# A change to a kernel

A Trainium2 kernel in Tile for eight cores. Each change is traced through the code before it is run; then its result is given, and at the end why.

## The inputs

From the reference program:

~~~python
D_MODEL = 1024
BATCH = 1
SEQ = 512
DEPTH = 2
HEAD_DIM = 64
MIX_WIDTH = D_MODEL
FOURIER_WIDTH = MIX_WIDTH // 2
N_HEADS = (MIX_WIDTH - FOURIER_WIDTH) // HEAD_DIM
N_KV_HEADS = 2
KV_GROUP = N_HEADS // N_KV_HEADS
WINDOW = 128
BLOCK = 128
ROPE_THETA = 10000.0
D_FF = 2816
CONV_WIDTH = 3
EPS = 1e-6
Q_COLS = N_HEADS * HEAD_DIM
KV_COLS = N_KV_HEADS * HEAD_DIM
IN_COLS = FOURIER_WIDTH + Q_COLS + 2 * KV_COLS
kernel_name = "hybrid_fourier_swa_convffn_encoder"
_drawn_inputs = setup_float32
def setup_float32(seed: int = 0) -> dict:
    key = jax.random.key(0)
    ks = jax.random.split(key, 16)
    f32 = jnp.float32
    res_scale = (2.0 * DEPTH) ** -0.5
    def nrm(k, shape, scale):
        return jax.random.normal(k, shape, f32) * scale
    return {
        "x": nrm(ks[0], (BATCH, SEQ, D_MODEL), 1.0),
        "norm1": 1.0 + nrm(ks[1], (DEPTH, D_MODEL), 0.02),
        "w_in": nrm(ks[2], (DEPTH, D_MODEL, IN_COLS), D_MODEL ** -0.5),
        "w_fourier": nrm(ks[3], (DEPTH, FOURIER_WIDTH, FOURIER_WIDTH), FOURIER_WIDTH ** -0.5),
        "b_fourier": nrm(ks[4], (DEPTH, FOURIER_WIDTH), 0.02),
        "q_norm": 1.0 + nrm(ks[5], (DEPTH, HEAD_DIM), 0.02),
        "k_norm": 1.0 + nrm(ks[6], (DEPTH, HEAD_DIM), 0.02),
        "sink": nrm(ks[7], (DEPTH, N_HEADS), 0.5),
        "g_fourier_out": 1.0 + nrm(ks[8], (DEPTH, FOURIER_WIDTH), 0.02),
        "g_attn_out": 1.0 + nrm(ks[9], (DEPTH, Q_COLS), 0.02),
        "w_o": nrm(ks[10], (DEPTH, MIX_WIDTH, D_MODEL), MIX_WIDTH ** -0.5 * res_scale),
        "norm2": 1.0 + nrm(ks[11], (DEPTH, D_MODEL), 0.02),
        "w_up": nrm(ks[12], (DEPTH, D_MODEL, 2 * D_FF), D_MODEL ** -0.5),
        "conv_w": nrm(ks[13], (DEPTH, CONV_WIDTH, 2 * D_FF), CONV_WIDTH ** -0.5),
        "conv_b": nrm(ks[14], (DEPTH, 2 * D_FF), 0.02),
        "w_down": nrm(ks[15], (DEPTH, D_FF, D_MODEL), D_FF ** -0.5 * res_scale),
    }
def setup_float32(seed=0):
    import zlib
    import numpy as np
    out = dict(_drawn_inputs(seed))
    spreads = {}
    factors = {'norm1': 3.169,
     'b_fourier': 3.3,
     'q_norm': 6.724,
     'k_norm': 7.362,
     'sink': 8.0,
     'g_fourier_out': 6.714,
     'g_attn_out': 5.834,
     'norm2': 5.515,
     'conv_b': 5.217}
    for name, (base, spread) in spreads.items():
        noise = np.random.default_rng([zlib.crc32(name.encode()), seed]).standard_normal(out[name].shape)
        drawn = base * np.exp(spread * noise) if base else spread * noise
        out[name] = __import__('jax').numpy.asarray(drawn.astype(out[name].dtype))
    for name, factor in factors.items():
        out[name] = (out[name] * factor).astype(out[name].dtype)
    return out
def setup_inputs():
    return {k: jnp.asarray(v).astype(jnp.bfloat16) for k, v in setup_float32(0).items()}
~~~

## The kernel

This version passes the check below.

~~~python
import numpy as np
import ml_dtypes
import concourse.bass as bass
from concourse import mybir
BF = mybir.dt.bfloat16
HF = mybir.dt.float16
F32 = mybir.dt.float32
I32 = mybir.dt.int32
ACTF = mybir.ActivationFunctionType
ALU = mybir.AluOpType
ALL = ("core_a", "core_b", "hbm")
GROUPS = [list(range(8))]
NEG = -60000.0
def input_shard_spec():
    return {"w_down": (None, ALL, None)}
def _tok(r, f):
    return 32 * r + f if f < 32 else 256 + 32 * r + (f - 32)
def _consts():
    bf = ml_dtypes.bfloat16
    n = 512
    own = np.array([[_tok(r, f) for f in range(64)] for r in range(8)])
    gtok = np.array([[[_tok(r, 4 * p + g) for g in range(4)] for p in range(16)] for r in range(8)]).reshape(128, 4)
    idx = np.arange(n)
    ang = 2.0 * np.pi * ((idx[:, None] * idx[None, :]) % n) / n
    C = np.cos(ang) / np.sqrt(n)
    S = np.sin(ang) / np.sqrt(n)
    dft = np.stack([C, -S], 0).reshape(2, 4, 128, n).transpose(2, 0, 1, 3)
    seq = np.zeros((8, 128, 4, 2, 64), np.float32)
    for r in range(8):
        seq[r, :, :, 0, :] = C[gtok][:, :, own[r]]
        seq[r, :, :, 1, :] = S[gtok][:, :, own[r]]
    d = 64
    inv = 1.0 / (10000.0 ** (np.arange(0, d, 2, dtype=np.float32) / d))
    a = own[:, None, :].astype(np.float32) * inv[None, :, None]
    cos = np.cos(a)
    sin = np.sin(a)
    cos64 = np.concatenate([cos, cos], 1)
    sin64 = np.concatenate([-sin, sin], 1)
    rope = np.stack([np.concatenate([cos64, cos64], 1), np.concatenate([sin64, sin64], 1)], 2)
    natural = own.reshape(-1)
    maskT = np.where(np.abs(own[:, :, None] - natural[None, None, :]) <= 128, 0.0, NEG)
    perm = np.zeros((128, 128))
    for i in range(128):
        j = i + 32 if (i % 64) < 32 else i - 32
        perm[j, i] = 1.0
    blk = np.zeros((128, 128))
    blk[:64, :64] = 1.0 / 64
    blk[64:, 64:] = 1.0 / 64
    eye = np.eye(128)
    dup = np.zeros((128, 128))
    swp = np.zeros((128, 128))
    for i in range(128):
        dup[i % 64, i] = 1.0
        swp[(i % 64 + 32) % 64, i] = 1.0
    mats = np.stack([eye, perm, blk, dup, swp], 1)
    selw = np.zeros((128, 136), np.float32)
    bck = np.zeros((8, 4, 128), np.float32)
    for hh in range(2):
        selw[64 * hh:64 * hh + 64, 8 + hh] = 1.0 / 64
        for j in range(4):
            bck[2 * j + hh, j, 64 * hh:64 * hh + 64] = 1.0
    return {
        "dft": dft.reshape(128, -1).astype(bf),
        "seq": seq.reshape(8 * 128, 512).astype(bf),
        "rope": rope.reshape(8 * 128, 128).astype(np.float32),
        "maskT": maskT.reshape(8 * 64, 512).astype(np.float16),
        "mats": mats.reshape(128, -1).astype(bf),
        "selw": selw.astype(np.float16),
        "bck": bck.reshape(8, -1).astype(np.float16),
    }
def kernel(tc, ins, outs):
    nc = tc.nc
    K = {k: nc.inline_tensor(v, name="cst_" + k) for k, v in _consts().items()}
    out = outs[0]
    pid = nc.sync.partition_id()
    from contextlib import ExitStack
    with ExitStack() as st:
        cp = st.enter_context(tc.sbuf_pool(name="const", bufs=1))
        wp = st.enter_context(tc.sbuf_pool(name="wts", bufs=1))
        ap = st.enter_context(tc.sbuf_pool(name="act", bufs=1))
        tp = st.enter_context(tc.sbuf_pool(name="tmp", bufs=1))
        tq = st.enter_context(tc.sbuf_pool(name="tmp2", bufs=2))
        pools = {t: st.enter_context(tc.psum_pool(name="ps" + t, bufs=n)) for t, n in (("a", 2), ("t", 4), ("b", 1), ("s", 1))}
        def ct(shape, dt, name):
            return cp.tile(shape, dt, name=name)
        dma = nc.sync.dma_start
        mats = ct([128, 5, 128], BF, "mats")
        nc.scalar.dma_start(out=mats[:].rearrange("p a b -> p (a b)"), in_=K["mats"][:, :])
        eye, perm, blk64, dupm, swpm = [mats[:, i, :] for i in range(5)]
        cmat = ct([128, 4, 128], BF, "cmat")
        one1k, one512, one1, epsm = [cmat[:, i, :] for i in range(4)]
        hi = float(ml_dtypes.bfloat16(1e-6))
        for ap_, v in ((one1k, 1.0 / 1024), (epsm, 0.0), (epsm[0:1], hi), (epsm[32:33], 1e-6 - hi),
                       (one512, 1.0 / 512), (one1, 1.0)):
            nc.vector.memset(ap_, v)
        prow1 = ct([16, 128], BF, "prow1")
        nc.scalar.dma_start(out=prow1[:], in_=ins["norm1"][:, :].rearrange("l (k p) -> (l k) p", p=128))
        xr = ct([64, 1024], BF, "xr")
        x2d = ins["x"][0]
        for h in range(2):
            dma(out=xr[32 * h:32 * h + 32, :], in_=x2d[bass.ds(pid * 32 + 256 * h, 32), :])
        prow2 = ct([16, 128], BF, "prow2")
        prow = ct([128, 128], BF, "prow")
        nc.gpsimd.memset(prow[:], 0.0)
        W = [{}, {}]
        for l in range(2):
            W[l]["up"] = wp.tile([128, 8, 2, 352], BF, name=f"wup{l}")
            W[l]["dn"] = wp.tile([128, 3, 1024], BF, name=f"wdn{l}")
        def load_in(l, parts):
            wi = ins["w_in"][l].rearrange("(k p) c -> p k c", p=128)
            res = []
            for nm in parts:
                lo, n = {"kv": (1024, 256), "u": (0, 512), "q": (512, 512)}[nm]
                W[l][nm] = wp.tile([128, 8, n], BF, name="w" + nm)
                for c in range(0, n, 256 if nm == "u" else n):
                    d = 256 if nm == "u" else n
                    res.append(dma(out=W[l][nm][:, :, c:c + d], in_=wi[:, :, lo + c:lo + c + d]))
            return res
        bfp = [ct([128, 512], BF, f"bfp{l}") for l in range(2)]
        for l in range(2):
            nc.gpsimd.memset(bfp[l][:], 0.0)
        def load_f(l):
            W[l]["f"] = wp.tile([128, 4, 512], BF, name="wf")
            return [dma(out=W[l]["f"][:], in_=ins["w_fourier"][l].rearrange("(k p) c -> p k c", p=128)),
                    dma(out=bfp[l][0:1, :], in_=ins["b_fourier"][l:l + 1, :])]
        def load_o(l):
            W[l]["of"] = wp.tile([128, 4, 1024], BF, name="wof")
            W[l]["oa"] = wp.tile([128, 4, 1024], BF, name="woa")
            return [dma(out=W[l]["of"][:], in_=ins["w_o"][l, 0:512, :].rearrange("(k p) c -> p k c", p=128))] + [
                dma(out=W[l]["oa"][64 * hh:64 * hh + 64],
                    in_=ins["w_o"][l, 512 + 256 * hh:768 + 256 * hh, :].rearrange("(i d) c -> d i c", d=64))
                for hh in range(2)]
        def load_up(l, gvs=(0, 1)):
            wu_ = ins["w_up"][l].rearrange("(k p) f -> p k f", p=128)
            return [dma(out=W[l]["up"][:, :, gv, :], in_=wu_[:, :, bass.ds(pid * 352 + 2816 * gv, 352)]) for gv in gvs]
        def load_dn(l):
            wd_ = ins["w_down"][l]
            return [dma(out=W[l]["dn"][:, 0:2, :], in_=wd_[0:256, :].rearrange("(j p) c -> p j c", p=128)),
                    dma(out=W[l]["dn"][0:96, 2, :], in_=wd_[256:352, :])]
        load_in(0, ["kv"])
        prowq = ct([4, 64], BF, "prowq")
        dma(out=prowq[0:2, :], in_=ins["q_norm"][:, :])
        dma(out=prowq[2:4, :], in_=ins["k_norm"][:, :])
        rope = ct([128, 2, 64], F32, "rope")
        dma(out=rope[:].rearrange("p a b -> p (a b)"), in_=K["rope"][bass.ds(pid * 128, 128), :])
        load_in(0, ["u", "q"])
        selw = ct([128, 136], HF, "selw")
        dma(out=selw[:], in_=K["selw"][:, :])
        bck = ct([128, 4, 128], HF, "bck")
        nc.gpsimd.memset(bck[:], 0.0)
        dma(out=bck[0:8].rearrange("p a b -> p (a b)"), in_=K["bck"][:, :])
        seq = ct([128, 4, 128], BF, "seq")
        dma(out=seq[:].rearrange("p a b -> p (a b)"), in_=K["seq"][bass.ds(pid * 128, 128), :])
        kkt = ct([128, 2, 2, 512], HF, "kkt")
        kk = [[kkt[:, l, hh, :] for hh in range(2)] for l in range(2)]
        qq = ct([128, 2, 4, 64], HF, "qq")
        def load_mask(l):
            return [dma(out=kkt[o, l, hh, :], in_=K["maskT"][bass.ds(pid * 64, 64), :])
                    for hh, o in ((0, slice(64, 128)), (1, slice(0, 64)))]
        load_mask(0)
        sinkb = ct([128, 16], BF, "sinkb")
        sk = ins["sink"].tensor if hasattr(ins["sink"], "tensor") else ins["sink"]
        dma(out=sinkb[:], in_=bass.AP(tensor=sk, offset=0, ap=[[0, 128], [1, 16]]))
        dft = [ct([128, 2, 4, 256], BF, f"dft{e}") for e in range(2)]
        crow = ct([8, 2, 352], BF, "crow")
        def load_rest():
            r = [dma(out=dft[e][:], in_=K["dft"][:, :].rearrange("p (a b c) -> p a b c", a=2, b=4)[:, :, :, 256 * e:256 * e + 256])
                 for e in range(2)]
            r += load_f(0)
            r.append(dma(out=prow[32:40, :], in_=ins["g_fourier_out"][:, :].rearrange("l (k p) -> (l k) p", p=128)))
            for l in range(2):
                for hh in range(2):
                    r.append(dma(out=prow[40 + 4 * l:44 + 4 * l, 64 * hh:64 * hh + 64],
                                 in_=ins["g_attn_out"][l, 256 * hh:256 * hh + 256].rearrange("(i d) -> i d", d=64)))
            r += load_o(0)
            r.append(dma(out=prow2[:], in_=ins["norm2"][:, :].rearrange("l (k p) -> (l k) p", p=128)))
            r.append(dma(out=crow[0:6], in_=ins["conv_w"][:, :, :].rearrange("l t (g c) -> (l t) g c", g=2)[:, :, bass.ds(pid * 352, 352)]))
            r.append(dma(out=crow[6:8], in_=ins["conv_b"][:, :].rearrange("l (g c) -> l g c", g=2)[:, :, bass.ds(pid * 352, 352)]))
            return r + load_up(0) + load_dn(0)
        ones64 = ct([128, 64], BF, "ones64")
        nc.vector.memset(ones64[:], 1.0)
        dum = ct([128, 4], F32, "dum")
        selb_eye = ct([128, 128], HF, "eyh")
        nc.gpsimd.tensor_copy(selb_eye[:], eye)
        for hh, o in ((0, slice(64, 128)), (1, slice(0, 64))):
            nc.gpsimd.tensor_scalar(qq[o, hh], eye[o, o].unsqueeze(1).to_broadcast([64, 4, 64]), -NEG, None, ALU.mult)
        def psum(shape, dt=F32, tag="a"):
            return pools[tag].tile(shape, dt, name="p" + tag, tag=tag)
        def warm(n, tag="t"):
            pw = psum([128, 512], F32, tag)
            for _ in range(n):
                nc.tensor.matmul(pw[:], eye, mats[:, 0:4, :], start=True, stop=True)
        def gate(d):
            tc.add_manual_dep(d.ins, cc.last_trigger.ins.name,
                              mybir.DependencyInfo(mybir.DependencyClass.Sync, mybir.DependencyReason.DATA),
                              reason="bulk load after the send")
        st.enter_context(tc.manual_schedule(engines={mybir.EngineType.PE, mybir.EngineType.Activation}))
        nc.scalar.activation(dum[:, 2:3], ones64[:, 0:1], ACTF.Sqrt)
        xT = ap.tile([128, 8, 64], F32, name="xT0")
        pn_ = psum([128, 16], BF, "s")
        nc.tensor.transpose(pn_[:], prow1[:], eye[0:16, 0:16])
        par1 = ct([128, 16], F32, "par1")
        nc.scalar.copy(par1[:], pn_[:])
        for e in range(2):
            pt = psum([128, 4, 64], BF)
            for k in range(4):
                nc.tensor.transpose(pt[:, k, :], xr[:, 512 * e + 128 * k:512 * e + 128 * k + 128], eye[0:64, 0:64])
            nc.vector.tensor_copy(xT[:, 4 * e:4 * e + 4], pt[:])
        sinkf = ct([128, 8], F32, "sinkf")
        nsink = ct([128, 8], F32, "nsink")
        par = ct([128, 128], F32, "par")
        cpar = ct([128, 6, 8], F32, "cpar")
        ctab = ct([128, 2, 2, 2, 64], F32, "ctab")
        def params_qk():
            parq = ct([64, 4], BF, "parq")
            pp_ = psum([64, 4], BF, "t")
            nc.tensor.transpose(pp_[:], prowq[:], eye[0:4, 0:4])
            nc.vector.tensor_copy(parq[:], pp_[:])
            warm(2)
            pq_ = psum([128, 2, 4], F32, "t")
            for a_ in range(2):
                nc.tensor.matmul(pq_[:, a_, :], (dupm, swpm)[a_][0:64, :], parq[:], start=True, stop=True)
            gq = ct([128, 2, 4], F32, "gq")
            nc.vector.tensor_copy(gq[:], pq_[:])
            for l in range(2):
                for qi in (1, 0):
                    for cs in range(2):
                        nc.gpsimd.tensor_scalar(ctab[:, l, qi, cs, :], rope[:, cs, :],
                                                gq[:, cs, 2 * qi + l:2 * qi + l + 1],
                                                0.125 if qi == 0 else 1.0, ALU.mult, ALU.mult)
        def params_sink():
            for i2 in range(2):
                hs = slice(64 * i2, 64 * i2 + 64)
                src = sinkb[hs].rearrange("p (c i) -> p i c", i=2)[:, i2]
                nc.vector.tensor_copy(sinkf[hs], src)
                nc.vector.tensor_scalar(nsink[hs], src, -1.0, None, ALU.mult)
        def params_rest():
            pp_ = psum([128, 128], BF, "t")
            nc.tensor.transpose(pp_[:], prow[:], eye)
            nc.vector.tensor_copy(par[:], pp_[:])
        par2 = ct([128, 16], F32, "par2")
        def params_norm2():
            pp_ = psum([128, 16], BF, "t")
            nc.tensor.transpose(pp_[:], prow2[:], eye[0:16, 0:16])
            nc.vector.tensor_copy(par2[:], pp_[:])
        def params_conv():
            pc_ = psum([128, 6, 8], BF, "t")
            for gv in range(2):
                for j in range(3):
                    sz = 128 if j < 2 else 96
                    nc.tensor.transpose(pc_[0:sz, 3 * gv + j, :], crow[:, gv, 128 * j:128 * j + sz], eye[0:8, 0:8])
            cv_, pv_ = [t_[:].rearrange("p (g j) c -> p g j c", g=2) for t_ in (cpar, pc_)]
            nc.scalar.copy(cv_[:, :, 0:2], pv_[:, :, 0:2])
            nc.scalar.copy(cv_[0:96, :, 2], pv_[0:96, :, 2])
        def newton(pss, out_dt, name):
            v = tp.tile([128, 64], F32, name="nv_" + name)
            y = tp.tile([128, 64], F32, name="ny_" + name)
            z = tp.tile([128, 64], out_dt, name="nz_" + name)
            t = tp.tile([128, 64], F32, name="nt_" + name)
            V = nc.vector
            V.tensor_scalar(y[:].bitcast(I32), pss.bitcast(I32), -0.5, 1597463007.0, ALU.mult, ALU.add)
            for it in range(2):
                V.tensor_tensor(t[:], y[:], y[:], ALU.mult)
                V.scalar_tensor_tensor(t[:], t[:], -0.5, pss, ALU.mult, ALU.mult)
                V.scalar_tensor_tensor((z if it else y)[:], t[:], 1.5, y[:], ALU.add, ALU.mult)
            return z
        def root(pss, out_dt, name):
            rt = tp.tile([128, 64], F32, name="rt_" + name)
            nc.scalar.activation(rt[:], pss, ACTF.Sqrt)
            z = tp.tile([128, 64], out_dt, name="rz_" + name)
            with nc.allow_low_precision(reason="the factor is a matmul operand"):
                nc.vector.reciprocal(z[:], rt[:])
            return z
        def norm(src, nk, ones, g, hname, rs_fn=root, nwarm=0, after=None, each=None, parts=None, pre=None, dve=False):
            sq = tp.tile([128, nk, 64], BF, name="sq" + str(nk))
            if dve:
                yc = tp.tile([128, nk, 64], HF, name="yc")
                nc.vector.tensor_copy(yc[:], src)
                src = yc[:]
            xg = tp.tile([128, nk, 64], F32, name="xg" + str(nk))
            pss = psum([128, 64], F32, "s")
            nc.tensor.matmul(pss[:], epsm, ones64[:], start=True, stop=False)
            for k0, k1 in parts or ([(0, 4)] if nk == 4 else [(0, 4), (4, 8)]):
                sl, hk = slice(k0, k1), k1 - k0
                if dve:
                    nc.vector.tensor_tensor(sq[:, sl], src[:, sl], src[:, sl], ALU.mult)
                else:
                    nc.scalar.activation(sq[:, sl], src[:, sl], ACTF.Square)
                (nc.gpsimd if nk == 8 else nc.vector).tensor_tensor(xg[:, sl], src[:, sl], g[:, sl].unsqueeze(2).to_broadcast([128, hk, 64]), ALU.mult)
                for k in range(k0, k1):
                    nc.tensor.matmul(pss[:], ones, sq[:, k, :], start=False, stop=(k == nk - 1))
            if pre:
                pre()
            if nwarm:
                warm(nwarm)
            rs = rs_fn(pss[:], F32, "n")
            if after:
                after()
            h = ap.tile([128, nk, 64], HF, name=hname)
            hk = nk // 2
            for e in range(2):
                sl = slice(hk * e, hk * e + hk)
                nc.vector.tensor_tensor(h[:, sl], xg[:, sl], rs[:].unsqueeze(1).to_broadcast([128, hk, 64]), ALU.mult)
                if each:
                    each(e, h[:, sl])
            return h
        def dummy(f, col):
            nc.scalar.activation(dum[:, col:col + 1], ones64[:, 0:1], f)
        uvs = [ap.tile([64, 642], BF, name=f"uvs{l}") for l in range(2)]
        uvg = [ap.tile([128, 4, 642], BF, name=f"uvg{l}") for l in range(2)]
        ks = [ap.tile([128, 64], HF, name=f"ks{l}") for l in range(2)]
        hg = [ap.tile([128, 2, 8, 4, 64], HF, name=f"hg{l}") for l in range(2)]
        dp = [ap.tile([128, 8, 4, 64], BF, name=f"dp{e}") for e in range(2)]
        dg = [ap.tile([128, 2, 8, 256], BF, name=f"dg{l}") for l in range(2)]
        og = [dg[0][0:64].rearrange("p e r c -> p (e r c)"), hg[0][0:64].rearrange("p e r k c -> p (e r k c)").bitcast(BF)]
        og = [o.rearrange("p (r c) -> p r c", r=8) for o in og]
        shared = [t for l in range(2) for t in (uvg[l][:], kk[l][0][0:64], kk[l][1][64:128], hg[l][:], dg[l][:])]
        cc = st.enter_context(tc.collective(replica_groups=GROUPS, shared_outs=shared, sems=20))
        semi = iter(cc.sems)
        def bcast(dst, src, **kw):
            s = next(semi)
            inc = cc.remote_dma_broadcast_einops(dst, src, remote_sem=s, **kw)
            cc.wait_inc(s, inc, acquire=[dst])
        for l in range(2):
            w = W[l]
            uv65 = uvs[l][:, 512:642].rearrange("t (h c) -> t h c", h=2)
            nc.gpsimd.memset(uv65[:, :, 64:65], 1.0)
            h = norm(xT[:], 8, one1k, par1[:, 8 * l:8 * l + 8], "h1", nwarm=4 * l, parts=[(0, 4), (4, 6), (6, 8)] if l else None,
                     pre=None if l else params_qk)
            def rotate(psx, n, qi, sumw):
                kb = tp.tile([128, n, 64], HF, name=f"kb{n}")
                sq = tp.tile([128, n, 64], HF, name=f"sqk{n}")
                nc.scalar.activation(sq[:], psx[:], ACTF.Square)
                nc.scalar.copy(kb[:], psx[:])
                t1 = tp.tile([128, n, 64], F32, name=f"t1_{n}")
                t2 = tp.tile([128, n, 64], F32, name=f"t2_{n}")
                cb = [ctab[:, l, qi, cs, :].unsqueeze(1).to_broadcast([128, n, 64]) for cs in range(2)]
                nc.vector.tensor_tensor(t1[:], kb[:], cb[0], ALU.mult)
                def sums():
                    pss = psum([128, 64], F32, "s")
                    nc.tensor.matmul(pss[:], epsm, ones64[:], start=True, stop=False)
                    for i in range(n):
                        nc.tensor.matmul(pss[:], sumw(i), sq[:, i, :], start=False, stop=(i == n - 1))
                    prot = psum([128, n, 64], F32, "t")
                    nc.tensor.matmul(prot[:].rearrange("p a b -> p (a b)"), perm, kb[:].rearrange("p a b -> p (a b)"),
                                     start=True, stop=True)
                    nc.vector.tensor_tensor(t2[:], prot[:], cb[1], ALU.mult)
                    nc.vector.tensor_tensor(t1[:], t1[:], t2[:], ALU.add)
                    return pss
                return t1, sums
            psk = psum([128, 1, 64])
            for k in range(8):
                nc.tensor.matmul(psk[:, 0, :], w["kv"][:, k, 0:128], h[:, k, :], start=(k == 0), stop=(k == 7))
            tk, ksums = rotate(psk, 1, 1, lambda i: blk64)
            psv = psum([64, 2, 64], F32, "b")
            def v_proj():
                for k in range(8):
                    nc.tensor.matmul(psv[:].rearrange("t a b -> t (a b)"), h[:, k, :], w["kv"][:, k, 128:256],
                                     start=(k == 0), stop=(k == 7))
            def k_chain():
                pssk = ksums()
                rk = root(pssk[:], F32, "k")
                nc.vector.tensor_tensor(ks[l][:], tk[:, 0, :], rk[:], ALU.mult)
                for hh in range(2):
                    hs = slice(64 * hh, 64 * hh + 64)
                    bcast(kk[l][hh][hs, :].rearrange("p (r f) -> p r f", r=8), ks[l][hs, :], repeat="R p f -> S p R f")
            def q_proj(mid=None):
                psq = psum([128, 4, 64])
                for i in range(4):
                    if i == 2 and mid:
                        mid()
                    for hh in range(2):
                        c0 = 256 * hh + 64 * i
                        for k in range(8):
                            nc.tensor.matmul(psq[64 * hh:64 * hh + 64, i, :], w["q"][:, k, c0:c0 + 64],
                                             h[:, k, :], start=(k == 0), stop=(k == 7))
                return rotate(psq, 4, 0, lambda i: selw[:, 8 - 2 * i:136 - 2 * i])
            def q_sums(qsums):
                pssq = qsums()
                rq = root(pssq[:], HF, "q")
                dummy(ACTF.Exp, 3)
                return rq
            def q_out(tq_, rq):
                pbk = psum([128, 4, 64], F32, "t")
                for i in range(4):
                    nc.tensor.matmul(pbk[:, i, :], bck[:, i, :], rq[:], start=True, stop=True)
                for hh in range(2):
                    hs = slice(64 * hh, 64 * hh + 64)
                    nc.vector.tensor_tensor(qq[hs, hh], tq_[hs], pbk[hs], ALU.mult)
            def u_proj(e):
                psu = psum([64, 256], F32, "t")
                for k in range(8):
                    nc.tensor.matmul(psu[:], h[:, k, :], w["u"][:, k, 256 * e:256 * e + 256], start=(k == 0), stop=(k == 7))
                if e == 0:
                    nc.scalar.copy(uvs[l][:, 0:256], psu[:])
                else:
                    nc.vector.tensor_copy(uvs[l][:, 256:512], psu[:])
                cs_ = slice(0, 256) if e == 0 else slice(256, 642)
                bcast(uvg[l][:, :, cs_], uvs[l][:, cs_], repeat="R (p g) c -> S (R p) g c", sizes={"g": 4})
            if l == 0:
                v_proj()
                k_chain()
                nc.scalar.copy(uv65[:, :, 0:64], psv[:])
                for d in load_rest():
                    gate(d)
                u_proj(0)
                u_proj(1)
                tq_, qsums = q_proj()
                warm(2, "a")
                rq = q_sums(qsums)
                warm(2, "a")
                q_out(tq_, rq)
            else:
                tq_, qsums = q_proj(k_chain)
                for d in load_o(1) + load_up(1, (1,)) + load_dn(1):
                    gate(d)
                v_proj()
                nc.scalar.copy(uv65[:, :, 0:64], psv[:])
                rq = q_sums(qsums)
                u_proj(0)
                q_out(tq_, rq)
                u_proj(1)
            def dft_seq():
                psz = psum([128, 4, 128], F32, "b")
                for c in range(4):
                    for g in range(4):
                        nc.tensor.matmul(psz[:, c, :], uvg[l][:, g, 128 * c:128 * c + 128], seq[:, g, :],
                                         start=(g == 0), stop=(g == 3))
                zt = tp.tile([128, 4, 128], BF, name="zt")
                (nc.vector.tensor_copy if l else nc.scalar.copy)(zt[:], psz[:])
                return zt
            def dft_feat():
                psf = psum([128, 4, 64], F32, "b")
                for m in range(4):
                    for c in range(4):
                        for cs in range(2):
                            nc.tensor.matmul(psf[:, m, :], dft[m // 2][:, cs, c, 128 * (m % 2):128 * (m % 2) + 128],
                                             zt[:, c, 64 * cs:64 * cs + 64], start=(c == 0 and cs == 0),
                                             stop=(c == 3 and cs == 1))
                fb = tp.tile([128, 4, 64], BF, name="fb")
                nc.vector.tensor_copy(fb[:], psf[:])
                return fb
            if l == 0:
                zt = dft_seq()
            mx = tp.tile([128, 4], F32, name="mx")
            def scores(ix):
                hh, p = ix // 2, ix % 2
                pS = psum([128, 512])
                nc.tensor.matmul(pS[:], qq[:, hh, 2 * p:2 * p + 2, :], kk[l][hh], start=True, stop=True)
                nc.vector.tensor_reduce(mx[:, ix:ix + 1], pS[:], mybir.AxisListType.X, ALU.max)
            mb = tp.tile([128, 4], BF, name="mb")
            mf = tp.tile([128, 4], F32, name="mf")
            D = tp.tile([128, 4, 128], BF, name="D")
            es = tp.tile([128, 4], F32, name="es")
            def neg_max(hh):
                cs_ = slice(2 * hh, 2 * hh + 2)
                nc.vector.scalar_tensor_tensor(mf[:, cs_], mx[:, cs_], -1.0, nsink[:, 4 * l + 2 * hh:4 * l + 2 * hh + 2],
                                               ALU.mult, ALU.min)
                for ix in range(2 * hh, 2 * hh + 2):
                    nc.scalar.activation(D[:, ix, :], eye, ACTF.Copy, scale=mf[:, ix:ix + 1])
            pT = []
            def scoresT(g):
                t_ = psum([128, 512], F32, "t")
                for hh in range(2):
                    nc.tensor.matmul(t_[:, 256 * hh:256 * hh + 256],
                                     kk[l][hh].rearrange("p (q g) -> p g q", g=4)[:, g],
                                     qq[:, hh].rearrange("p a b -> p (a b)"), start=(hh == 0), stop=False)
                pT.append(t_)
            if l == 0:
                params_sink()
            scores(0)
            scores(1)
            scoresT(0)
            scoresT(1)
            scores(2)
            neg_max(0)
            scoresT(2)
            scoresT(3)
            scores(3)
            neg_max(1)
            if l == 0:
                fb = dft_feat()
            nc.vector.tensor_copy(mb[:], mf[:])
            nc.vector.tensor_tensor(es[:], sinkf[:, 4 * l:4 * l + 4], mb[:], ALU.add)
            nc.scalar.activation(es[:], es[:], ACTF.Exp)
            if l == 1:
                zt = dft_seq()
            PT = []
            def exps(gs):
                for g in gs:
                    nc.tensor.matmul(pT[g][:], one1, D[:].rearrange("p a b -> p (a b)"), start=False, stop=True)
                    P = tp.tile([128, 512], BF, name=f"PT{g}")
                    nc.scalar.activation(P[:], pT[g][:], ACTF.Exp)
                    PT.append(P)
            exps(range(4))
            if l == 1:
                fb = dft_feat()
            else:
                params_rest()
            psy = psum([128, 4, 64], F32, "b")
            for m in range(4):
                nc.tensor.matmul(psy[:, m, :], bfp[l][:, 128 * m:128 * m + 128], ones64[:], start=True, stop=False)
                for c in range(4):
                    nc.tensor.matmul(psy[:, m, :], w["f"][:, c, 128 * m:128 * m + 128], fb[:, c, :],
                                     start=False, stop=(c == 3))
            pY = psum([128, 2, 2, 65], F32, "a")
            for g in range(4):
                for hh in range(2):
                    for p in range(2):
                        nc.tensor.matmul(pY[:, p, hh, :], PT[g][:, 256 * hh + 128 * p:256 * hh + 128 * p + 128],
                                         uvg[l][:, g, 512 + 65 * hh:577 + 65 * hh],
                                         start=(g == 0 and hh == 0 and p == 0),
                                         stop=(g == 3 and hh == 1 and p == 1))
            yfn = norm(psy[:], 4, one512, par[:, 32 + 4 * l:36 + 4 * l], "yfn", rs_fn=newton, dve=True,
                       after=lambda: dummy(ACTF.Sqrt, 2))
            den = tp.tile([128, 2, 2], F32, name="den")
            nc.vector.tensor_tensor(den[:], pY[:, :, :, 64], es[:].rearrange("q (hh p) -> q p hh", p=2), ALU.add)
            nc.vector.reciprocal(den[:], den[:])
            yq = tp.tile([128, 2, 2, 64], HF, name="yq")
            nc.vector.tensor_tensor(yq[:], pY[:, :, :, 0:64], den[:].unsqueeze(3).to_broadcast([128, 2, 2, 64]), ALU.mult)
            yas = []
            for c in range(2):
                ya = psum([128, 4, 64], HF, "t")
                for p in range(2):
                    nc.tensor.transpose(ya[:, 2 * p:2 * p + 2, :].rearrange("p a b -> p (a b)"),
                                        yq[:, p].rearrange("q h d -> q (h d)"), selb_eye[:])
                yas.append(ya)
            yan = ap.tile([128, 4, 64], HF, name="yan")
            nc.vector.tensor_tensor(yan[:], yas[0][:], par[:, 40 + 4 * l:44 + 4 * l].unsqueeze(2).to_broadcast([128, 4, 64]),
                                    ALU.mult)
            sqa = tp.tile([128, 4, 64], BF, name="sq4")
            nc.scalar.activation(sqa[:], yas[1][:], ACTF.Square)
            pso = psum([128, 8, 64], F32, "b")
            for m in range(8):
                for c in range(4):
                    nc.tensor.matmul(pso[:, m, :], w["of"][:, c, 128 * m:128 * m + 128], yfn[:, c, :],
                                     start=(c == 0), stop=(c == 3))
                if m == 3:
                    pss = psum([128, 64], F32, "s")
                    nc.tensor.matmul(pss[:], epsm, ones64[:], start=True, stop=False)
                    for k in range(4):
                        nc.tensor.matmul(pss[:], one512, sqa[:, k, :], start=False, stop=(k == 3))
                    ra = root(pss[:], F32, "a")
            xf = ap.tile([128, 8, 64], F32, name="xf")
            nc.vector.tensor_tensor(xf[:], xT[:], pso[:], ALU.add)
            x2 = ap.tile([128, 8, 64], F32, name="x2")
            ta = tp.tile([128, 8, 64], F32, name="ta")
            for e in range(2):
                pso = psum([128, 4, 64], F32, "a")
                for m in range(4):
                    for c in range(4):
                        m0 = 512 * e + 128 * m
                        nc.tensor.matmul(pso[:, m, :], w["oa"][:, c, m0:m0 + 128], yan[:, c, :],
                                         start=(c == 0), stop=(c == 3))
                sl = slice(4 * e, 4 * e + 4)
                nc.vector.tensor_tensor(ta[:, sl], pso[:], ra[:].unsqueeze(1).to_broadcast([128, 4, 64]), ALU.mult)
                nc.vector.tensor_tensor(x2[:, sl], xf[:, sl], ta[:, sl], ALU.add)
            def send(e, hs):
                bcast(hg[l][:, e], hs, repeat="R p k f -> S p R k f")
            if l == 0:
                params_norm2()
            norm(x2[:], 8, one1k, par2[:, 8 * l:8 * l + 8], "h2", nwarm=6, each=send,
                 after=lambda: dummy(ACTF.Silu, 0))
            if l == 0:
                for d in load_in(1, ["kv", "q", "u"]) + load_mask(1) + load_f(1) + load_up(1, (0,)):
                    gate(d)
                params_conv()
            warm(4)
            hv = hg[l][:].rearrange("p e r k (h f) -> p e k h r f", h=2)
            tiles = [(j, gv) for j in range(3) for gv in range(2)]
            pu = {}
            def up(ti, e):
                j, gv = tiles[ti]
                sz = 128 if j < 2 else 96
                if e == 0:
                    pu[ti] = psum([128, 512], F32, "t")
                for k in range(4):
                    nc.tensor.matmul(pu[ti][0:sz, :], w["up"][:, 4 * e + k, gv, 128 * j:128 * j + sz], hv[:, e, k],
                                     start=(e == 0 and k == 0), stop=(e == 1 and k == 3))
            acts, cvs = [], {}
            def conv(ti):
                j, gv = tiles[ti]
                sz = 128 if j < 2 else 96
                p_ = pu[ti]
                cp_ = cpar[0:sz, 3 * gv + j, :]
                ctap = [cp_[:, 3 * l + t:3 * l + t + 1] for t in range(3)]
                t = tq.tile([128, 512], F32, name="cv%d" % gv)
                nc.scalar.activation(t[0:sz, :], p_[0:sz, :], ACTF.Identity, bias=cp_[:, 6 + l:7 + l], scale=ctap[1])
                nc.vector.scalar_tensor_tensor(t[0:sz, 1:512], p_[0:sz, 0:511], ctap[0],
                                               t[0:sz, 1:512], ALU.mult, ALU.add)
                nc.vector.scalar_tensor_tensor(t[0:sz, 0:511], p_[0:sz, 1:512], ctap[2],
                                               t[0:sz, 0:511], ALU.mult, ALU.add)
                if gv == 0:
                    cvs[j] = t
                else:
                    sg = tq.tile([128, 512], F32, name="sg")
                    nc.scalar.activation(sg[0:sz, :], cvs[j][0:sz, :], ACTF.Silu)
                    cvs[j] = sg
                    at = tp.tile([128, 512], BF, name=f"at{j}")
                    eng = nc.vector if j == 2 else nc.gpsimd
                    eng.tensor_tensor(at[0:sz, :], cvs[j][0:sz, :], t[0:sz, :], ALU.mult)
                    acts.append(at)
            for ti in range(3):
                up(ti, 0)
            for ti in range(3):
                up(ti, 1)
                conv(ti)
            for ti in range(3, 6):
                up(ti, 0)
                up(ti, 1)
                conv(ti)
            dummy(ACTF.Sqrt, 2)
            pds = {}
            def down(m, js):
                if js[0] == 0:
                    pds[m] = psum([128, 512], F32, "aabstttt"[m])
                for j in js:
                    sz = 128 if j < 2 else 96
                    nc.tensor.matmul(pds[m][:], w["dn"][0:sz, j, 128 * m:128 * m + 128], acts[j][0:sz, :],
                                     start=(j == 0), stop=(j == 2))
            def evac(m):
                dst = dp[m // 4][:].rearrange("p s m (h f) -> p m h s f", h=2)[:, m % 4]
                src = pds[m][:].rearrange("p (h s f) -> p h s f", h=2, s=8)
                if m % 2:
                    nc.vector.tensor_copy(dst, src)
                else:
                    nc.scalar.copy(dst, src)
            def a2a(e):
                bcast(dg[l][:, e], dp[e][:].rearrange("p s m f -> p s (m f)"), rearrange="R p S c -> S p R c")
            for m in range(7):
                down(m, (0, 1))
            for m in range(8):
                down(m, (2,) if m < 7 else (0, 1, 2))
                evac(m)
                if m == 3:
                    a2a(0)
            a2a(1)
            xT = ap.tile([128, 8, 64], F32 if l == 0 else BF, name=f"xT{l + 1}")
            for k0, k1 in ((0, 4), (4, 6), (6, 8)):
                e, n, c0 = k0 // 4, k1 - k0, 64 * (k0 % 4)
                px = psum([128, n, 64], F32, "a" if e else "b")
                for r in range(8):
                    nc.tensor.matmul(px[:].rearrange("p a b -> p (a b)"), eye, dg[l][:, e, r, c0:c0 + 64 * n],
                                     start=(r == 0), stop=(r == 7))
                sl = slice(k0, k1)
                nc.vector.tensor_tensor(xT[:, sl], x2[:, sl], px[:], ALU.add)
                if l == 0:
                    if e == 0:
                        warm(5)
                    continue
                po = psum([64, 128 * n], BF, "t")
                for k in range(n):
                    nc.tensor.transpose(po[:, 128 * k:128 * k + 128], xT[:, k0 + k, :], eye)
                ob = ap.tile([64, 128 * n], BF, name=f"ob{k0}")
                nc.vector.tensor_copy(ob[:], po[:])
                o0 = 128 * (k0 % 4)
                bcast(og[e][:, :, o0:o0 + 128 * n], ob[:], repeat="R p c -> S p R c")
                for h_ in range(2):
                    nc.sync.dma_start(
                        out=out[0, 256 * h_:256 * h_ + 256, 128 * k0:128 * k1].rearrange("(r f) c -> f r c", f=32),
                        in_=og[e][32 * h_:32 * h_ + 32, :, o0:o0 + 128 * n])
~~~

## The check

Each version is built for the chip and then run in the instruction-level simulator with its race detector on. The run must end, and the outputs must be finite and agree with the reference within bounds. A version can fail by a data race, a semaphore race, a deadlock, NaN or inf, wrong values, a read of memory that it has not written, or a refusal by the build. The simulator fills memory that was never written with NaN and refuses most reads of bytes that still belong to an earlier tile. Tile gives a tile its slot at its first write; tiles of one tag take their slots in the order in which the code first writes them, while other ready work may be reordered; a deadlock over slots is found when the kernel is built.

## Change 1, to the kernel above

~~~diff
--- before.py
+++ after.py
@@ -412,14 +412,14 @@
                 q_out(tq_, rq)
             else:
                 tq_, qsums = q_proj(k_chain)
-                for d in load_o(1) + load_up(1, (1,)) + load_dn(1):
-                    gate(d)
                 v_proj()
                 nc.scalar.copy(uv65[:, :, 0:64], psv[:])
                 rq = q_sums(qsums)
                 u_proj(0)
                 q_out(tq_, rq)
                 u_proj(1)
+                for d in load_o(1) + load_up(1, (1,)) + load_dn(1):
+                    gate(d)
             def dft_seq():
                 psz = psum([128, 4, 128], F32, "b")
                 for c in range(4):
@@ -457,7 +457,10 @@
                 nc.vector.scalar_tensor_tensor(mf[:, cs_], mx[:, cs_], -1.0, nsink[:, 4 * l + 2 * hh:4 * l + 2 * hh + 2],
                                                ALU.mult, ALU.min)
                 for ix in range(2 * hh, 2 * hh + 2):
-                    nc.scalar.activation(D[:, ix, :], eye, ACTF.Copy, scale=mf[:, ix:ix + 1])
+                    if hh == 0:
+                        nc.scalar.activation(D[:, ix, :], eye, ACTF.Copy, scale=mf[:, ix:ix + 1])
+                    else:
+                        nc.vector.tensor_scalar(D[:, ix, :], eye, mf[:, ix:ix + 1], None, ALU.mult)
             pT = []
             def scoresT(g):
                 t_ = psum([128, 512], F32, "t")
@@ -493,16 +496,11 @@
                     nc.scalar.activation(P[:], pT[g][:], ACTF.Exp)
                     PT.append(P)
             exps(range(4))
+            dummy(ACTF.Sqrt, 2)
             if l == 1:
                 fb = dft_feat()
             else:
                 params_rest()
-            psy = psum([128, 4, 64], F32, "b")
-            for m in range(4):
-                nc.tensor.matmul(psy[:, m, :], bfp[l][:, 128 * m:128 * m + 128], ones64[:], start=True, stop=False)
-                for c in range(4):
-                    nc.tensor.matmul(psy[:, m, :], w["f"][:, c, 128 * m:128 * m + 128], fb[:, c, :],
-                                     start=False, stop=(c == 3))
             pY = psum([128, 2, 2, 65], F32, "a")
             for g in range(4):
                 for hh in range(2):
@@ -511,8 +509,12 @@
                                          uvg[l][:, g, 512 + 65 * hh:577 + 65 * hh],
                                          start=(g == 0 and hh == 0 and p == 0),
                                          stop=(g == 3 and hh == 1 and p == 1))
-            yfn = norm(psy[:], 4, one512, par[:, 32 + 4 * l:36 + 4 * l], "yfn", rs_fn=newton, dve=True,
-                       after=lambda: dummy(ACTF.Sqrt, 2))
+            psy = psum([128, 4, 64], F32, "b")
+            for m in range(4):
+                nc.tensor.matmul(psy[:, m, :], bfp[l][:, 128 * m:128 * m + 128], ones64[:], start=True, stop=False)
+                for c in range(4):
+                    nc.tensor.matmul(psy[:, m, :], w["f"][:, c, 128 * m:128 * m + 128], fb[:, c, :],
+                                     start=False, stop=(c == 3))
             den = tp.tile([128, 2, 2], F32, name="den")
             nc.vector.tensor_tensor(den[:], pY[:, :, :, 64], es[:].rearrange("q (hh p) -> q p hh", p=2), ALU.add)
             nc.vector.reciprocal(den[:], den[:])
@@ -528,23 +530,13 @@
             yan = ap.tile([128, 4, 64], HF, name="yan")
             nc.vector.tensor_tensor(yan[:], yas[0][:], par[:, 40 + 4 * l:44 + 4 * l].unsqueeze(2).to_broadcast([128, 4, 64]),
                                     ALU.mult)
-            sqa = tp.tile([128, 4, 64], BF, name="sq4")
+            sqa = tp.tile([128, 4, 64], BF, name="sqa")
             nc.scalar.activation(sqa[:], yas[1][:], ACTF.Square)
-            pso = psum([128, 8, 64], F32, "b")
-            for m in range(8):
-                for c in range(4):
-                    nc.tensor.matmul(pso[:, m, :], w["of"][:, c, 128 * m:128 * m + 128], yfn[:, c, :],
-                                     start=(c == 0), stop=(c == 3))
-                if m == 3:
-                    pss = psum([128, 64], F32, "s")
-                    nc.tensor.matmul(pss[:], epsm, ones64[:], start=True, stop=False)
-                    for k in range(4):
-                        nc.tensor.matmul(pss[:], one512, sqa[:, k, :], start=False, stop=(k == 3))
-                    ra = root(pss[:], F32, "a")
-            xf = ap.tile([128, 8, 64], F32, name="xf")
-            nc.vector.tensor_tensor(xf[:], xT[:], pso[:], ALU.add)
+            yfn = norm(psy[:], 4, one512, par[:, 32 + 4 * l:36 + 4 * l], "yfn", dve=True)
+            pss = psum([128, 64], F32, "s")
             x2 = ap.tile([128, 8, 64], F32, name="x2")
             ta = tp.tile([128, 8, 64], F32, name="ta")
+            psa = []
             for e in range(2):
                 pso = psum([128, 4, 64], F32, "a")
                 for m in range(4):
@@ -552,9 +544,25 @@
                         m0 = 512 * e + 128 * m
                         nc.tensor.matmul(pso[:, m, :], w["oa"][:, c, m0:m0 + 128], yan[:, c, :],
                                          start=(c == 0), stop=(c == 3))
+                psa.append(pso)
+                if e == 0:
+                    nc.tensor.matmul(pss[:], epsm, ones64[:], start=True, stop=False)
+                    for k in range(4):
+                        nc.tensor.matmul(pss[:], one512, sqa[:, k, :], start=False, stop=(k == 3))
+                    ra = root(pss[:], F32, "a")
+            for e in range(2):
                 sl = slice(4 * e, 4 * e + 4)
-                nc.vector.tensor_tensor(ta[:, sl], pso[:], ra[:].unsqueeze(1).to_broadcast([128, 4, 64]), ALU.mult)
-                nc.vector.tensor_tensor(x2[:, sl], xf[:, sl], ta[:, sl], ALU.add)
+                nc.vector.tensor_tensor(ta[:, sl], psa[e][:], ra[:].unsqueeze(1).to_broadcast([128, 4, 64]), ALU.mult)
+                (nc.vector, nc.gpsimd)[e].tensor_tensor(ta[:, sl], ta[:, sl], xT[:, sl], ALU.add)
+            for e in range(2):
+                sl = slice(4 * e, 4 * e + 4)
+                pso = psum([128, 4, 64], F32, "t")
+                for m in range(4):
+                    for c in range(4):
+                        m0 = 512 * e + 128 * m
+                        nc.tensor.matmul(pso[:, m, :], w["of"][:, c, m0:m0 + 128], yfn[:, c, :],
+                                         start=(c == 0), stop=(c == 3))
+                nc.vector.tensor_tensor(x2[:, sl], ta[:, sl], pso[:], ALU.add)
             def send(e, hs):
                 bcast(hg[l][:, e], hs, repeat="R p k f -> S p R k f")
             if l == 0:
@@ -636,6 +644,15 @@
                     a2a(0)
             a2a(1)
             xT = ap.tile([128, 8, 64], F32 if l == 0 else BF, name=f"xT{l + 1}")
+            def to_out(k0, k1):
+                e, n = k0 // 4, k1 - k0
+                po = psum([64, 128 * n], BF, "t")
+                for k in range(n):
+                    nc.tensor.transpose(po[:, 128 * k:128 * k + 128], xT[:, k0 + k, :], eye)
+                ob = ap.tile([64, 128 * n], BF, name=f"ob{k0}")
+                nc.vector.tensor_copy(ob[:], po[:])
+                o0 = 128 * (k0 % 4)
+                bcast(og[e][:, :, o0:o0 + 128 * n], ob[:], repeat="R p c -> S p R c")
             for k0, k1 in ((0, 4), (4, 6), (6, 8)):
                 e, n, c0 = k0 // 4, k1 - k0, 64 * (k0 % 4)
                 px = psum([128, n, 64], F32, "a" if e else "b")
@@ -644,18 +661,16 @@
                                      start=(r == 0), stop=(r == 7))
                 sl = slice(k0, k1)
                 nc.vector.tensor_tensor(xT[:, sl], x2[:, sl], px[:], ALU.add)
-                if l == 0:
-                    if e == 0:
-                        warm(5)
-                    continue
-                po = psum([64, 128 * n], BF, "t")
-                for k in range(n):
-                    nc.tensor.transpose(po[:, 128 * k:128 * k + 128], xT[:, k0 + k, :], eye)
-                ob = ap.tile([64, 128 * n], BF, name=f"ob{k0}")
-                nc.vector.tensor_copy(ob[:], po[:])
-                o0 = 128 * (k0 % 4)
-                bcast(og[e][:, :, o0:o0 + 128 * n], ob[:], repeat="R p c -> S p R c")
-                for h_ in range(2):
-                    nc.sync.dma_start(
-                        out=out[0, 256 * h_:256 * h_ + 256, 128 * k0:128 * k1].rearrange("(r f) c -> f r c", f=32),
-                        in_=og[e][32 * h_:32 * h_ + 32, :, o0:o0 + 128 * n])
+                if e == 0:
+                    if l == 0:
+                        warm(4)
+                    else:
+                        to_out(0, 4)
+            if l == 1:
+                to_out(4, 6)
+                to_out(6, 8)
+                for e in range(2):
+                    for h_ in range(2):
+                        nc.sync.dma_start(
+                            out=out[0, 256 * h_:256 * h_ + 256, 512 * e:512 * e + 512].rearrange("(r f) c -> f r c", f=32),
+                            in_=og[e][32 * h_:32 * h_ + 32])
~~~

### Trace

1. Hunks in order.
- Layer 1 gated loads (`load_o(1) + load_up(1, (1,)) + load_dn(1)`) move behind `u_proj(1)`; this touches wof, woa, wup1, wdn1 and `cc.last_trigger`.
- `neg_max`: for `hh == 1`, D columns 2 and 3 are written by VectorE.
- `dummy(ACTF.Sqrt, 2)` follows `exps`.
- psy (tag b) moves behind pY (tag a).
- sqa gets its own name, and the yfn `norm` moves behind it with the default `root`.
- xf goes. The `oa` products come first in two "a" tiles, then the `of` products in two "t" tiles; GpSimd adds xT to ta for e=1.
- `to_out` is split off, the output DMAs are merged to 512 columns, and warm goes from 5 to 4.

2. Loads. Could a consumer now come before its load, or could the gate close a cycle? The first layer-1 readers of `w["of"]`, `w["oa"]`, up and dn are the out-projection, `up` and `down`, all written after `u_proj(1)`. The tiles wof and woa have one slot each, whose layer-0 readers feed x2 and so come before layer 1. `cc.last_trigger` is now the u broadcast of e=1, which depends on `uvs[1]`, written from w["u"], w["kv"] and h. Those weights come from `load_in(1, ...)`, coded in layer 0 and gated on an earlier send. The trigger needs none of the moved loads, so no cycle is formed.

3. D. Is `nc.vector.tensor_scalar(D[:, ix, :], eye, mf[:, ix:ix + 1], None, ALU.mult)` legal and equal? eye is SBUF bf16 [128,128], and mf is an fp32 [128,1] pointer scalar, which the Trainium skill's VectorE page allows at its own dtype. Both start at partition 0. The product is mf on the diagonal and zero elsewhere, rounded to bf16, the same rounding `mb` gets by `tensor_copy(mb[:], mf[:])`. The maximum therefore still cancels against `es`. Columns 0:2 come from ScalarE and 2:4 from VectorE; they are disjoint, and the `one1` matmul that reads all of D waits on both.

4. PSUM tag b (one slot). Layer 0 order: psv, psz, psf, psy, then px for (0,4) after pds[2]. psf is read by the `fb` copy before psy can use `fb`. psy is read only by `nc.vector.tensor_copy(yc[:], src)`, because `dve` then replaces src. The old 8x64 pso in b is gone. pds[2] comes long after yc. In layer 1 the order is psz, psf, psy, and `zt` frees psz. PE runs in written order, and each release depends only on earlier PE work.

5. Tag a (two slots). After the four pS tiles, each released by its `tensor_reduce`, come pY (2·2·65·4 = 1040 bytes), psa[0] and psa[1]. pY is last read by `yq`, and psa[0] needs yan, made from yq, so a slot is available. Both psa tiles stay live until `ta`, which needs `ra`. Does `ra` need a slot that they hold? Its `pss` is tag s, and its matmuls sit between the two psa groups in PE order. They need sqa and the s slot only, and psa[1] can use the slot pY left. No circular hold.

6. Tag s (one slot). The `norm` pss is opened by epsm, summed over four sq slices and read by the ScalarE Sqrt in `root`. The next pss is first written after psa[0]. ScalarE's written order is Square(yas[1]), Sqrt for yfn, Sqrt for ra. Square needs the transposes, which precede both pss groups on PE. The earlier s tile, pssq, was freed by `q_sums`. Calling `psum(...)` before the loop does not take the slot early; the first write does.

7. Tag t (four slots). pT[0..3] are freed one by one by Exp; in layer 0 `params_rest` takes one. Then ya0, ya1, the two `of` tiles, and the norm2 transpose and warm. ya0 is freed by yan and ya1 by sqa, while two slots are free regardless. Each `of` tile waits on yfn and is read by the x2 add. At the end pds[4..7] take all four; `evac` frees them before po, which takes at most three.

8. Could start flags of one group wipe another? pY clears its bank only at g=0, hh=0, p=0. Moving psy places it in another bank. In each psa and `of` tile the column blocks m are closed one after another: a start at m=1 clears bits, not data, and m=0 is complete by then. That holds for psy as well.

9. SBUF names. sqa now has its own tag of 512 bytes, while xf (2048 bytes) and newton's four tiles go, so space shrinks. With the old shared name "sq4", sqa and the norm's sq would have competed for one slot in this new order; the separate name removes that. rt_n and rz_n are reused by yfn between h1 and h2: rz_n's last reader, the yfn multiply, precedes x2 and hence the h2 reciprocal. No early overwrite.

10. Operands of the sum. `ta = psa*ra`, then `ta + xT`, then `x2 = ta + pso`: xT + of + oa·ra, the old sum in another grouping. Each VectorE instruction has one PSUM input. The GpSimd add for e=1 reads ta and xT, both SBUF, satisfying the rule that GpSimd has no PSUM access. xT is fp32 in both layers at this point; the bf16 xT2 is made later. Is `ra` safe across its reads? It is written once per layer, before both `ta` products. No stale value arises.

11. Root for yfn: Sqrt of mean square plus epsm, then `reciprocal` to F32, which is newton's function without its truncation. The dummy Sqrt touches dum only. The g slice `par[:, 32+4l:...]` is written by `params_rest` before the layer-0 norm.

12. Tail. PE order in layer 1: px(0,4), four transposes, px(4,6), px(6,8), four more transposes. The first transposes need only the xT add of 0:4. px tiles use b, a, a, so nothing blocks. ob0, ob4 and ob6 have separate names. Semaphores: 8 broadcasts per layer, 16, plus 3 outputs is 19 of `sems=20`.

13. Can og overwrite bytes a slower core still reads? og[0] aliases dg[0] and og[1] aliases hg[0]. A core sends og only after reading dg[1] blocks from all eight cores. Each sender built its layer-1 dp from activations that followed its layer-0 up products and its xT1 additions, so those reads are over.

14. Merged DMA: og[e][32h:32h+32] is [32, 8, 512]; the destination is 256 rows as (r=8, f=32) by 512 columns, also [32, 8, 512]. For e=1 it reads both ranges 0:256 and 256:512. Does it wait for both broadcasts? Each `cc.wait_inc(s, inc, acquire=[dst])` marks its own range and both are coded before the DMA, so the overlapping read depends on both. The four DMAs cover all 512 rows and 1024 columns.

15. Weighing. No step leaves a fault open. The riskiest new access is the e=1 output DMA over two separately received ranges, closed by the two `acquire=[dst]` calls; next is holding both psa banks while ra is formed, closed by `pss` lying in tag s. A pass is forecast.

Verdict before the run: it passes the check (chance of passing: 88 in 100).

### Result

The version passed the check.

## Why change 1 passed

A near version deadlocked:

~~~text
concourse.bass_interp.DeadlockException: Deadlock detected!
Tile sq4_621 (needed by I-627, InstTensorTensor from kernel.py::286) is waiting for a slot of tag 'sq4' (without tag= or offset=, a tile's tag is its name) of pool 'tmp' (bufs=1); all of that tag's slots are held by sq4_619.
If the tiles on a line above must be live at the same time, raise bufs= for their tag or give some of them another tag.
Core 0, ins I-629, InstMatmult from kernel.py::291 deadlocked waiting for instruction I-627, InstTensorTensor from kernel.py::286 to complete in instruction I-629
[cut]
~~~

From that version to this one:

~~~diff
--- before.py
+++ after.py
@@ -531,5 +531,5 @@
             nc.vector.tensor_tensor(yan[:], yas[0][:], par[:, 40 + 4 * l:44 + 4 * l].unsqueeze(2).to_broadcast([128, 4, 64]),
                                     ALU.mult)
-            sqa = tp.tile([128, 4, 64], BF, name="sq4")
+            sqa = tp.tile([128, 4, 64], BF, name="sqa")
             nc.scalar.activation(sqa[:], yas[1][:], ACTF.Square)
             yfn = norm(psy[:], 4, one512, par[:, 32 + 4 * l:36 + 4 * l], "yfn", dve=True)
~~~

The place nearest to breaking is the slot of `sqa`. In `norm`, `name="sq" + str(nk)` with nk = 4 gives tag `sq4`, and pool `tmp` has `bufs=1`. The change writes `sqa` before `yfn = norm(psy[:], ...)`, while `sqa`'s readers, `nc.tensor.matmul(pss[:], one512, sqa[:, k, :], ...)`, stand after psa[0], behind `norm`'s own matmuls. PE runs in written order under `tc.manual_schedule`.

With the name `sq4` this closes a cycle. `norm`'s `sq` waits for the slot, the slot waits for the reads of `sqa`, and those reads sit on PE behind `norm`'s matmuls, which wait for `sq`. The message shows two of these links: sq4_621, needed by I-627 (an InstTensorTensor, so `norm`'s square under `dve`, since `sqa` is written by an activation), finds the slot held by sq4_619 (then `sqa`, which the only other `tile()` call with that tag makes), and InstMatmult I-629 waits for I-627. That the reads of `sqa` stand behind that matmul on PE is read from the code.

The two versions differ only in that name; `name="sqa"` gives the tile its own slot. The kernel before the change also used `sq4`, but there `norm` came first, so its `sq` was read before `sqa` was written. The rule, one tag sharing `bufs` slots, comes from the message. The near version was refused in the build; nothing of it reached a chip.

The trace in hindsight. Step 9 decided it: sharing "sq4" would have made `sqa` and the norm's `sq` compete "for one slot in this new order". It did not follow that competition to the PE cycle that the near run shows.

Step 4, "In layer 1 the order is psz, psf, psy", is false: psv takes tag b first there too, and is freed by the copy into `uv65`. Step 10, "Each VectorE instruction has one PSUM input", is false: the e=0 add of `ta` and `xT` has none; at most one is right. Step 8, "Moving psy places it in another bank", gives a wrong reason: psy has tag b and pY tag a before the move as well as after it, so the move changes no bank.

The pass settles, for the simulator, the doubts on the two held psa banks, the 19 semaphores of 20 and the merged output DMAs.

To carry over. When a producer is moved ahead of a helper call that allocates tiles by a computed name, expand that name and check whether a one-slot tag is then held by a tile whose readers stand later on the same in-order engine than the helper's own instructions.
